# A change to a kernel

A Trainium2 kernel in Tile for eight cores. Each change is traced through the code before it is run; then its result is given, and at the end why.

## The inputs

From the reference program:

~~~python
D_MODEL = 1024
BATCH = 1
SEQ = 512
DEPTH = 2
GRID_W = 64
CTX_LEN = 256
HEAD_DIM = 64
MIX_W = D_MODEL
POOL_W = MIX_W // 4
POOL_WINDOWS = (2, 4, 8, 16)
POOL_GW = POOL_W // len(POOL_WINDOWS)
ATT_W = MIX_W // 2
ATT_HEADS = ATT_W // HEAD_DIM
ATT_KV_HEADS = max(1, ATT_HEADS // 4)
ATT_GROUP = ATT_HEADS // ATT_KV_HEADS
ATT_KV_W = ATT_KV_HEADS * HEAD_DIM
WINDOW = 128
ATT_BLOCK = 128
HG_VW = MIX_W - POOL_W - ATT_W
HG_HEADS = HG_VW // HEAD_DIM
HG_DK = HEAD_DIM
HG_DV = HEAD_DIM
HG_KW = HG_HEADS * HG_DK
HG_CHUNK = 64
IN_SIZES = (POOL_W, ATT_W, ATT_KV_W, ATT_KV_W, HG_KW, HG_KW, HG_KW, HG_VW, HG_VW)
IN_W = sum(IN_SIZES)
D_FF = 4 * D_MODEL
ROPE_BASE = 10000.0
EPS = 1e-6
NEG_BIG = -1e30
kernel_name = "hybrid_pool_swa_hgrn2_prefix_dit"
_drawn_inputs = setup_float32
def setup_float32(seed: int = 0) -> dict:
    key = jax.random.key(0)
    ks = jax.random.split(key, 20)
    nrm = lambda k, shape, s: jax.random.normal(k, shape, jnp.float32) * s
    return {
        'x': nrm(ks[0], (BATCH, SEQ, D_MODEL), 1.0),
        'c': nrm(ks[1], (BATCH, D_MODEL), 1.0),
        'ctx': nrm(ks[2], (BATCH, CTX_LEN, D_MODEL), 1.0),
        'c_ctx': nrm(ks[3], (D_MODEL,), 1.0),
        'w_ada': nrm(ks[4], (DEPTH, D_MODEL, 6 * D_MODEL), D_MODEL ** -0.5),
        'b_ada': nrm(ks[5], (DEPTH, 6 * D_MODEL), 0.02),
        'norm1_w': 1.0 + nrm(ks[6], (DEPTH, D_MODEL), 0.1),
        'w_in': nrm(ks[7], (DEPTH, D_MODEL, IN_W), D_MODEL ** -0.5),
        'pool_w': nrm(ks[8], (DEPTH, len(POOL_WINDOWS), POOL_GW, POOL_GW), POOL_GW ** -0.5),
        'pool_scale': 1.0 + nrm(ks[9], (DEPTH, POOL_W), 0.1),
        'attn_sink': nrm(ks[10], (DEPTH, ATT_HEADS), 0.5),
        'hg_lower': nrm(ks[11], (DEPTH, 2, HG_KW), 0.5),
        'hg_norm_w': 1.0 + nrm(ks[12], (DEPTH, HG_DV), 0.1),
        'w_out': nrm(ks[13], (DEPTH, MIX_W, D_MODEL), MIX_W ** -0.5),
        'norm2_w': 1.0 + nrm(ks[14], (DEPTH, D_MODEL), 0.1),
        'w_mlp1': nrm(ks[15], (DEPTH, D_MODEL, D_FF), D_MODEL ** -0.5),
        'w_mlp2': nrm(ks[16], (DEPTH, D_FF, D_MODEL), D_FF ** -0.5),
        'final_norm_w': 1.0 + nrm(ks[17], (D_MODEL,), 0.1),
    }
def setup_float32(seed=0):
    import zlib
    import numpy as np
    out = dict(_drawn_inputs(seed))
    spreads = {}
    factors = {'attn_sink': 8.0, 'hg_lower': 8.0}
    for name, (base, spread) in spreads.items():
        noise = np.random.default_rng([zlib.crc32(name.encode()), seed]).standard_normal(out[name].shape)
        drawn = base * np.exp(spread * noise) if base else spread * noise
        out[name] = __import__('jax').numpy.asarray(drawn.astype(out[name].dtype))
    for name, factor in factors.items():
        out[name] = (out[name] * factor).astype(out[name].dtype)
    return out
def setup_inputs():
    return {k: jnp.asarray(v).astype(jnp.bfloat16) for k, v in setup_float32(0).items()}
~~~

## The kernel

This version passes the check below.

~~~python
from concourse import mybir, bass
import numpy as np
import ml_dtypes
AF = mybir.ActivationFunctionType
ALU = mybir.AluOpType
AX = mybir.AxisListType
BF = mybir.dt.bfloat16
F32 = mybir.dt.float32
U16 = mybir.dt.uint16
G8 = [list(range(8))]
ALL = ("core_a", "core_b", "hbm")
EPS = 1e-6
CH = 32
BIG = 1e36
def input_shard_spec():
    return {
        "x": (None, ALL, None),
        "ctx": (None, ALL, None),
        "w_ada": (None, None, ALL),
        "b_ada": (None, ALL),
        "w_mlp1": (None, None, ALL),
        "w_mlp2": (None, ALL, None),
        "attn_sink": (None, ALL),
        "hg_lower": (None, None, ("core_a", "core_b")),
        "pool_scale": (None, ALL),
    }
def _bf16_consts():
    parts = {}
    i = np.arange(128)
    parts["avg"] = np.full((128, 128), 1.0 / 128)
    parts["mprev"] = np.where(i[None, :] >= i[:, None], 0.0, -1e30)
    parts["mnext"] = np.where(i[None, :] <= i[:, None], 0.0, -1e30)
    rot = np.zeros((128, 128))
    for o in range(128):
        if o % 32 < 16:
            rot[o + 16, o] = -1.0
        else:
            rot[o - 16, o] = 1.0
    parts["rot"] = rot
    sel = np.zeros((128, 4, 64))
    for t in range(4):
        for p in range(128):
            sel[p, t, t * 16 + p % 16] = 1.0
    parts["sel"] = sel.reshape(128, 256)
    parts["ones64"] = np.full((128, 32), 1.0 / 64)
    vm = np.zeros((128, 4, 32))
    for p in range(128):
        vm[p, p // 32, :] = 1.0
    parts["vmask"] = vm.reshape(128, 128)
    n = 512
    inv = 10000.0 ** (-np.arange(0, 32, 2, dtype=np.float64) / 32)
    pos = np.arange(n)
    ar = (pos // 64)[None, :] * inv[:, None]
    ac = (pos % 64)[None, :] * inv[:, None]
    ang = np.concatenate([ar, ar, ac, ac], 0)
    sc = np.concatenate([np.full(64, 0.125), np.ones(64)])[:, None]
    parts["cos"] = np.concatenate([np.cos(ang)] * 2, 0) * sc
    parts["sin"] = np.concatenate([np.sin(ang)] * 2, 0) * sc
    off, o, arrs = {}, 0, []
    for k, v in parts.items():
        off[k] = (o, v.shape[1])
        o += v.shape[1]
        arrs.append(v)
    return np.concatenate(arrs, 1).astype(ml_dtypes.bfloat16), off
def _f32_consts():
    mf = np.zeros((128, 128), np.float32)
    mb = np.zeros((128, 128), np.float32)
    hf = np.zeros((128, 8), np.float32)
    for t in range(128):
        mid = t // CH * CH + CH // 2
        if t >= mid:
            mf[mid:t + 1, t] = 1.0
            mb[mid:t, t] = -1.0
        else:
            mf[t + 1:mid, t] = -1.0
            mb[t:mid, t] = 1.0
        hf[t, t // (CH // 2)] = 1.0
    return np.concatenate([mf, mb, hf], 1)
def _mask_consts():
    s = np.arange(128)[:, None]
    t = np.arange(128)[None, :]
    same = s // CH == t // CH
    return np.stack([same & (s <= t), same & (s >= t)], 1).astype(np.uint16).reshape(128, 256)
def _bands():
    out = np.zeros((4, 128, 5, 128))
    s = np.arange(128)[:, None]
    t = np.arange(128)[None, :]
    for g, w in enumerate((2, 4, 8, 16)):
        h = w // 2
        eye = (s == t)
        inw = (s >= t - h) & (s < t + h)
        out[g, :, 0] = inw / w - eye
        cf = np.minimum(t + h, 1 << 30) - np.maximum(t - h, 0)
        out[g, :, 1] = inw / cf - eye
        cl = np.minimum(t + h, 128) - (t - h)
        out[g, :, 2] = inw / cl - eye
        out[g, :, 3] = ((s - 128 >= t - h) & (s - 128 < t + h)) / w
        out[g, :, 4] = ((s + 128 >= t - h) & (s + 128 < t + h)) / w
    return out.reshape(4, 128, 640).astype(ml_dtypes.bfloat16)
def kernel(tc, ins, outs):
    nc = tc.nc
    act, dve, pool_e, pe = nc.scalar, nc.vector, nc.gpsimd, nc.tensor
    pid = nc.sync.partition_id()
    act.preload_act_table_set("natural_log_exp_and_others")
    with tc.sbuf_pool(name="sb", bufs=1) as sb, tc.psum_pool(name="ps", bufs=1) as ps:
        cnt = [0]
        inlayer = [None]
        def T(shape, dt=BF, name="t", tag=None, bufs=None):
            cnt[0] += 1
            if tag is None:
                if inlayer[0] is None:
                    tag = "%s_%d" % (name, cnt[0])
                else:
                    base = name if name != "t" else "%s_%s_%s" % (name, "x".join(map(str, shape)), "f" if dt == F32 else "b")
                    n = inlayer[0].get(base, 0)
                    inlayer[0][base] = n + 1
                    tag = "%s_%d" % (base, n)
            return sb.tile(shape, dt, name=tag if inlayer[0] is None else "%s_%d" % (name, cnt[0]), tag=tag, bufs=bufs)
        def P1():
            return ps.tile([128, 512], F32, name="p1", tag="p1", bufs=2)
        def P2():
            return ps.tile([128, 1024], F32, name="p2", tag="p2", bufs=2)
        junk = ps.tile([128, 512], F32, name="junk", tag="junk", bufs=1)
        def dep(a, b):
            tc.add_manual_dep(a.ins, b.ins.name, mybir.DependencyInfo(mybir.DependencyClass.Sync, mybir.DependencyReason.DATA), reason="paced")
        def warm(n, after, src=None):
            with tc.high_priority(offset=-3000):
                for _ in range(n):
                    r = cb[:, 0:512] if src is None else src
                    m = pe.matmul(junk[:, 0:r.shape[1]], lhsT=ident, rhs=r, start=True, stop=True)
                    dep(m, after)
        gate_inst = [None]
        def ld(out, in_):
            i = nc.sync.dma_start(out=out, in_=in_)
            if gate_inst[0] is not None:
                dep(i, gate_inst[0])
        wada0 = T([128, 8, 768], name="wada", tag="wada")
        def ld_wada(w, l, j):
            ld(w[:, :, j * 256:(j + 1) * 256], ins["w_ada"][l, :, j * 256:(j + 1) * 256].rearrange("(k p) c -> p k c", p=128))
        ld_wada(wada0, 0, 0)
        Vc = T([16, 128])
        ld(Vc[0:8], ins["c"][0, :].rearrange("(k p) -> k p", p=128))
        ld(Vc[8:16], ins["c_ctx"][:].rearrange("(k p) -> k p", p=128))
        id_d = nc.inline_tensor(np.eye(128).astype(ml_dtypes.bfloat16), name="idc")
        idt = T([128, 128])
        ld(idt[:], id_d[:, :])
        ident = idt[:]
        xb = T([96, 1024], name="xb", tag="gm")
        ld(xb[0:64], ins["x"][0])
        ld(xb[64:96], ins["ctx"][0])
        ld_wada(wada0, 0, 1)
        ld_wada(wada0, 0, 2)
        cbn, off = _bf16_consts()
        cb_d = nc.inline_tensor(cbn, name="cbc")
        cb = T([128, cbn.shape[1]])
        def C(n):
            return cb[:, off[n][0]:off[n][0] + off[n][1]]
        wada = [wada0]
        Vn = T([44, 128])
        ld(Vn[0:12], ins["b_ada"][:, :].rearrange("l (j p) -> (l j) p", p=128))
        ld(Vn[12:28], ins["norm1_w"][:, :].rearrange("l (j p) -> (l j) p", p=128))
        ld(Vn[28:44], ins["norm2_w"][:, :].rearrange("l (j p) -> (l j) p", p=128))
        VT = T([128, 44], F32)
        def load_ada1():
            w = T([128, 8, 768], name="wada", tag="wada")
            for j in range(3):
                ld_wada(w, 1, j)
            wada.append(w)
        Wqk, Wn, Wg, Wo, W1, W2 = [], [], [], [], [], []
        sinkT, plw, vecs_in = [], [], []
        def col(l, o, n):
            return ins["w_in"][l][:, bass.ds(o, n)].rearrange("(k p) c -> p k c", p=128)
        def load_qk(l):
            a = T([128, 8, 128], name="wqk", tag="wqk")
            ld(a[:, :, 0:64], col(l, pid * 64 + 256, 64))
            ld(a[:, :, 64:128], col(l, (pid // 4) * 64 + 768, 64))
            Wqk.append(a)
        def load_in(l):
            wi = ins["w_in"][l]
            if l == 1:
                load_qk(l)
            b = T([128, 8, 352], name="wn", tag="wn")
            for i, (o, n) in enumerate(((1024, 64), (1280, 64), (1536, 64))):
                ld(b[:, :, i * 64:(i + 1) * 64], col(l, (pid // 2) * 64 + o, 64))
            ld(b[:, :, 192:224], col(l, pid * 32 + 1792, 32))
            ld(b[:, :, 224:288], col(l, (pid // 4) * 64 + 896, 64))
            ld(b[:, :, 288:352], col(l, (pid // 2) * 64, 64))
            Wn.append(b)
        def load_g(l):
            wi = ins["w_in"][l]
            g = T([128, 8, 256], name="wg", tag="wg")
            ld(g[:], wi[:, 2048:2304].rearrange("(k p) c -> p k c", p=128))
            Wg.append(g)
            s = T([128, 1])
            ld(s[:], ins["attn_sink"][l:l + 1, :].to_broadcast([128, 1]))
            pw = T([64, 32])
            ld(pw[:], ins["pool_w"][l, bass.ds(pid // 2, 1), :, bass.ds((pid % 2) * 32, 32)].rearrange("g c d -> (g c) d"))
            sc = T([32, 1])
            ld(sc[:], ins["pool_scale"][l, :].rearrange("(p o) -> p o", o=1))
            h = T([128, 1])
            for i in range(2):
                ld(h[i * 64:(i + 1) * 64], ins["hg_norm_w"][l, :].rearrange("(p o) -> p o", o=1))
            f = T([128, 4], F32, tag="vec%d" % l)
            vecs_in.append((sc, h))
            sinkT.append((f, s))
            plw.append(pw)
        def prep(l, after):
            sc, h = vecs_in[l]
            f = sinkT[l][0]
            dep(dve.tensor_copy(f[0:32, 2:3], sc[:]), after)
            dep(dve.tensor_copy(f[:, 3:4], h[:]), after)
        def load_out(l):
            o = T([128, 8, 1024], name="wo", tag="wo")
            wo = ins["w_out"][l]
            ld(o[0:64], wo[256:768, :].rearrange("(r p) c -> p r c", p=64))
            ld(o[64:96], wo[768:1024, :].rearrange("(r p) c -> p r c", p=32))
            ld(o[96:128], wo[0:256, :].rearrange("(r p) c -> p r c", p=32))
            Wo.append(o)
        def load_mlp(l):
            a = T([128, 8, 512], name="w1", tag="w1")
            ld(a[:], ins["w_mlp1"][l].rearrange("(k p) c -> p k c", p=128))
            b = T([128, 4, 1024], name="w2", tag="w2")
            ld(b[:], ins["w_mlp2"][l].rearrange("(k p) c -> p k c", p=128))
            W1.append(a), W2.append(b)
        cf = T([128, 264], F32)
        cf_d = nc.inline_tensor(_f32_consts(), name="cfc")
        mk = T([128, 2, 128], U16)
        mk_d = nc.inline_tensor(_mask_consts(), name="mkc")
        bd = T([128, 5, 128])
        bd_d = nc.inline_tensor(_bands(), name="bdc")
        hl = T([128, 2, 2, 64])
        def load_consts():
            ld(cb[:], cb_d[:, :])
            ld(cf[:], cf_d[:, :])
            ld(mk[:].rearrange("p a b -> p (a b)"), mk_d[:, :])
            ld(bd[:].rearrange("p a b -> p (a b)"), bd_d[bass.ds(pid // 2, 1), :, :].rearrange("g p f -> (g p) f"))
            ld(hl[:].rearrange("p a b c -> p (a b c)"), ins["hg_lower"][:, :, :].rearrange("a b c -> (a b c)")[None, :].to_broadcast([128, 256]))
        load_qk(0)
        AT = T([128, 2, 6, 128], name="AT")
        pool_e.memset(AT[:], 0.0)
        mallT = [T([128, 8, 12], name="mall") for _ in range(2)]
        hTl = [T([128, 8, 512], name="hTl") for _ in range(2)]
        hTc = [T([128, 8, 256], name="hTc") for _ in range(2)]
        mix = [T([128, 8, 96], name="mix"), T([128, 8, 64], name="mix")]
        rsl = [T([128, 4, 1024], name="rsl")] * 2
        rsc = T([128, 2, 1024], name="rsc")
        fin = hTl[0]
        shared = [t[:] for t in mallT + hTl + hTc + mix + [rsl[0], rsc]]
        with tc.collective(replica_groups=G8, shared_outs=shared, sems=28) as cc:
            sems = list(cc.sems)
            def bcast(dst, src, **kw):
                s = sems.pop()
                inc = cc.remote_dma_broadcast_einops(dst, src, remote_sem=s, **kw)
                return lambda: cc.wait_inc(s, inc, acquire=[dst])
            def AG(dst, src):
                return bcast(dst, src, repeat="R p f -> S p R f")
            def AGT2(dst, src):
                ws = [bcast(dst[:, 4 * i:4 * i + 4].rearrange("p k (r t) -> p k r t", r=8), src[:, 4 * i:4 * i + 4], repeat="R p k t -> S p k R t") for i in range(2)]
                return lambda: [w() for w in ws]
            def AGT(dst, src):
                return bcast(dst[:].rearrange("p k (r t) -> p k r t", r=8), src[:], repeat="R p k t -> S p k R t")
            def sigm(r, z, tmp):
                act.activation(tmp, z, AF.Exp, scale=-1.0)
                act.activation(tmp, tmp, AF.Ln, bias=1.0)
                act.activation(r, tmp, AF.Exp, scale=-1.0)
            cz = T([128, 16], F32)
            ct = T([128, 16], F32)
            sil = T([128, 2, 8])
            vp = P1()
            pe.matmul(vp[:, 0:16], lhsT=Vc[:], rhs=ident[0:16, 0:16], start=True, stop=True)
            dve.tensor_scalar(cz[:], vp[:, 0:16], -43.0, None, ALU.max)
            sigm(ct[:], cz[:], ct[:])
            dve.tensor_tensor(sil[:].rearrange("p a b -> p (a b)"), cz[:], ct[:], ALU.mult)
            def vecs():
                vp = P1()
                pe.matmul(vp[:, 0:44], lhsT=Vn[:], rhs=ident[0:44, 0:44], start=True, stop=True)
                dve.tensor_copy(VT[:], vp[:, 0:44])
            bT = [VT[:, 0:6], VT[:, 6:12]]
            nw = [[VT[:, 12 + 8 * l:20 + 8 * l], VT[:, 28 + 8 * l:36 + 8 * l]] for l in range(2)]
            def ada_mm(l, p, js):
                for j in js:
                    for k in range(8):
                        pe.matmul(p[:, j * 2:(j + 1) * 2], lhsT=wada[l][:, k, j * 128:(j + 1) * 128], rhs=sil[:, :, k], start=(k == 0), stop=(k == 7))
            def ada(l, p=None):
                if p is None:
                    p = P1()
                    ada_mm(l, p, range(6))
                m = T([128, 6, 2], name="mT")
                r = dve.tensor_tensor(m[:], p[:, 0:12].rearrange("p (j c) -> p j c", c=2), bT[l][:, :, None].to_broadcast([128, 6, 2]), ALU.add)
                w = AG(mallT[l][:], m[:].rearrange("p j c -> p (j c)"))
                return w, r
            def ada_post(l):
                m = mallT[l][:].rearrange("p r (j c) -> p (r j) c", c=2)
                r = {}
                for i in range(2):
                    A = T([128, 8, 2], F32)
                    B = T([128, 8, 2], F32)
                    dve.scalar_tensor_tensor(A[:], m[:, (3 * i + 1) * 8:(3 * i + 2) * 8, :], 1.0, nw[l][i][:, :, None].to_broadcast([128, 8, 2]), ALU.add, ALU.mult)
                    dve.tensor_copy(B[:], m[:, 3 * i * 8:(3 * i + 1) * 8, :])
                    r["A%d" % i], r["B%d" % i] = A, B
                return r
            def ada_gate(l, r, i):
                m = mallT[l][:].rearrange("p r (j c) -> p (r j) c", c=2)
                sec = m[:, (3 * i + 2) * 8:(3 * i + 3) * 8, :]
                gm = T([128, 8, 96], name="gm", tag="gm")
                pool_e.tensor_copy(gm[:, :, 0:64], sec[:, :, 0:1].to_broadcast([128, 8, 64]))
                pool_e.tensor_copy(gm[:, :, 64:96], sec[:, :, 1:2].to_broadcast([128, 8, 32]))
                g = T([96, 1024], name="gate", tag="gate%d" % i)
                for hf in range(2):
                    p = P1()
                    for k in range(4):
                        pe.matmul(p[0:96, k * 128:(k + 1) * 128], lhsT=gm[:, hf * 4 + k, :], rhs=ident, start=True, stop=True)
                    act.copy(g[:, hf * 512:(hf + 1) * 512], p[0:96])
                r["G%d" % i] = g
            gate_mm = [None]
            xr = T([96, 1024], F32, name="xr")
            xn = T([96, 1024], name="xn")
            st = T([96, 8], F32, name="st")
            epst = T([128, 1], F32)
            dve.memset(epst[:], EPS)
            def sqsum(a, b, hf):
                cs = slice(hf * 512, (hf + 1) * 512)
                act.activation(xn[a:b, cs], xr[a:b, cs], AF.Square, scale=1.0 / 32, accum_out=st[a:b, hf:hf + 1])
            def rstd_fin(a, b):
                dve.tensor_tensor(st[a:b, 2:3], st[a:b, 0:1], st[a:b, 1:2], ALU.add)
                act.activation(st[a:b, 3:4], st[a:b, 2:3], AF.Ln, bias=epst[a:b])
                act.activation(st[a:b, 4:5], st[a:b, 3:4], AF.Exp, scale=-0.5)
            def xnorm(a, b):
                for hf in range(2):
                    cs = slice(hf * 512, (hf + 1) * 512)
                    dve.tensor_scalar(xn[a:b, cs], xr[a:b, cs], st[a:b, 4:5], None, ALU.mult)
            def modT(a, b, A, B, c):
                n = b - a
                p = P1()
                h = T([128, 8, n], name="hown")
                for k in range(8):
                    pe.matmul(p[:, k * n:(k + 1) * n], lhsT=xn[a:b, k * 128:(k + 1) * 128], rhs=ident[a:b, a:b], start=True, stop=True)
                pv = p[:, 0:8 * n].rearrange("p (k t) -> p k t", k=8)
                if A is None:
                    act.copy(h[:], pv)
                    return h
                hm_ = T([128, 8, n], name="hmod", tag="hmod%d" % n)
                dve.tensor_tensor(hm_[:], pv, A[:, :, c:c + 1].to_broadcast([128, 8, n]), ALU.mult)
                dve.tensor_tensor(h[:], hm_[:], B[:, :, c:c + 1].to_broadcast([128, 8, n]), ALU.add)
                return h
            def resid(p, a, b, G):
                for hf in range(2):
                    cs = slice(hf * 512, (hf + 1) * 512)
                    ty = T([96, 512], F32, name="ty", tag="ty%d" % hf)
                    dve.tensor_tensor(ty[a:b], p[hf][a:b, :], G[a:b, cs], ALU.mult)
                    dve.tensor_tensor(xr[a:b, cs], xr[a:b, cs], ty[a:b], ALU.add)
                    sqsum(a, b, hf)
            act.activation(xn[:], xb[:], AF.Square, scale=1.0 / 32, accum_out=st[:, 0:1])
            act.activation(st[:, 3:4], st[:, 0:1], AF.Ln, bias=epst[0:96])
            act.activation(st[:, 4:5], st[:, 3:4], AF.Exp, scale=-0.5)
            for hf in range(2):
                cs = slice(hf * 512, (hf + 1) * 512)
                dve.tensor_scalar(xn[:, cs], xb[:, cs], st[:, 4:5], None, ALU.mult)
            vecs()
            adp = P1()
            ada_mm(0, adp, range(4))
            dve.tensor_copy(xr[:], xb[:])
            raw_l = modT(0, 64, None, None, 0)
            wl = AGT(hTl[0], raw_l)
            raw_c = modT(64, 96, None, None, 1)
            wc = AGT(hTc[0], raw_c)
            ada_mm(0, adp, range(4, 6))
            w, gate_inst[0] = ada(0, adp)
            warm(11, gate_inst[0], wada[0][:, 0, 0:512])
            load_in(0)
            load_consts()
            load_g(0)
            gate_inst[0] = None
            w()
            mods = [ada_post(0), None]
            md = mods[0]
            wl()
            wc()
            for k in range(8):
                dve.tensor_scalar(hTl[0][:, k, :], hTl[0][:, k, :], md["A0"][:, k, 0:1], md["B0"][:, k, 0:1], ALU.mult, ALU.add)
            for k in range(8):
                dve.tensor_scalar(hTc[0][:, k, :], hTc[0][:, k, :], md["A0"][:, k, 1:2], md["B0"][:, k, 1:2], ALU.mult, ALU.add)
            own_l = T([128, 8, 64])
            own_c = T([128, 8, 32])
            for o, rw, c in ((own_l, raw_l, 0), (own_c, raw_c, 1)):
                n = 64 if c == 0 else 32
                pool_e.tensor_tensor(o[:], rw[:], md["A0"][:, :, c:c + 1].to_broadcast([128, 8, n]), ALU.mult)
                pool_e.tensor_tensor(o[:], o[:], md["B0"][:, :, c:c + 1].to_broadcast([128, 8, n]), ALU.add)
            for l in range(2):
                inlayer[0] = {}
                ctxq = l == 0
                nt = 96 if ctxq else 64
                md = mods[l]
                def gates():
                    gp = P1()
                    for m in range(2):
                        for k in range(8):
                            pe.matmul(gp[:, m * 96:m * 96 + 64], lhsT=Wg[l][:, k, m * 128:(m + 1) * 128], rhs=own_l[:, k, :], start=(k == 0), stop=(k == 7))
                        if ctxq:
                            for k in range(8):
                                pe.matmul(gp[:, m * 96 + 64:m * 96 + 96], lhsT=Wg[l][:, k, m * 128:(m + 1) * 128], rhs=own_c[:, k, :], start=(k == 0), stop=(k == 7))
                    gz = T([128, 2, nt], F32, name="gz")
                    gr = T([128, 2, nt], F32, name="gr")
                    gs = T([128, 8, nt], name="gs")
                    dve.tensor_scalar(gz[:], gp[:, 0:192].rearrange("p (m t) -> p m t", m=2)[:, :, 0:nt], -43.0, None, ALU.max)
                    sigm(gr[:], gz[:], gr[:])
                    dve.scalar_tensor_tensor(gz[:], gz[:], sinkT[l][0][:, 3:4], gr[:], ALU.mult, ALU.mult)
                    for r in range(8):
                        q = (r % 4) * 32
                        pool_e.tensor_copy(gs[64:96, r, :], gz[q:q + 32, r // 4, :])
                    ada_gate(l, md, 0)
                    ada_gate(l, md, 1)
                    return gs
                if l == 1:
                    prep(1, gate_mm[0])
                    gs = gates()
                    wl()
                HL, HC = hTl[0], hTc[0]
                qkl = P1()
                for k in range(8):
                    first_mm = pe.matmul(qkl[:], lhsT=Wqk[l][:, k, :], rhs=HL[:, k, :], start=(k == 0), stop=(k == 7))
                    if k == 0:
                        gate_inst[0] = first_mm
                sv, inlayer[0] = inlayer[0], None
                if l == 0:
                    load_out(0)
                load_mlp(l)
                if l == 0:
                    load_ada1()
                gate_inst[0] = None
                inlayer[0] = sv
                qb = T([128, 512], name="qb")
                qbi = act.copy(qb[:], qkl[:])
                rp = P1()
                pe.matmul(rp[:], lhsT=C("rot"), rhs=qb[:], start=True, stop=True)
                t1 = T([128, 512])
                t2 = T([128, 512])
                dve.tensor_tensor(t1[:], qb[:], C("cos"), ALU.mult)
                dve.tensor_tensor(t2[:], rp[:], C("sin"), ALU.mult)
                qT = T([64, 512], name="qT")
                kT = T([64, 512], name="kT")
                dve.tensor_tensor(qT[:], t1[0:64], t2[0:64], ALU.add)
                dve.tensor_tensor(kT[:], t1[64:128], t2[64:128], ALU.add)
                zc = T([128, 6, 192], F32, name="zc", tag="x8")
                nat = T([128, 6, 160], name="nat")
                def proj_pair(g):
                    p = P2()
                    for i in range(2):
                        ti = 2 * g + i
                        for k in range(8):
                            if ti < 2:
                                lh = HC[:, k, ti * 128:(ti + 1) * 128]
                            else:
                                lh = HL[:, k, (ti - 2) * 128:(ti - 1) * 128]
                            pe.matmul(p[:, i * 512:i * 512 + 352], lhsT=lh, rhs=Wn[l][:, k, :], start=(k == 0), stop=(k == 7))
                    pv = p[:].rearrange("p (t c) -> p t c", t=2)
                    sl = slice(2 * g, 2 * g + 2)
                    dve.tensor_scalar(zc[:, sl, :], pv[:, :, 0:192], -43.0, None, ALU.max)
                    act.copy(nat[:, sl, :], pv[:, :, 192:352])
                sg = T([128, 6, 192], F32, name="sg", tag="x4b")
                tmp = T([128, 6, 192], F32, name="tmp", tag="x4c")
                hq = T([128, 6, 64], name="hq")
                kk = T([128, 6, 128], name="kk")
                qt = T([128, 6, 2, 64], name="qt")
                kt = T([128, 6, 2, 64], name="kt")
                vb = T([128, 6, 4, 32], name="vb")
                ZT = T([128, 6, 2, 128], name="ZT")
                Hs = T([128, 48], F32, name="Hs")
                U = T([128, 32, 24], F32, name="U", tag="x2")
                if l == 1:
                    gg = T([128, 6, 128], F32, name="gg")
                    lb = T([128, 2, 64], F32)
                    oml = T([128, 2, 64], F32)
                    dep(dve.tensor_tensor(lb[:], hl[:, 1], hl[:, 0], ALU.subtract), qbi)
                    dve.tensor_scalar(lb[:], lb[:], -43.0, None, ALU.max)
                    sigm(lb[:], lb[:], oml[:])
                    dve.tensor_scalar(oml[:], lb[:], -1.0, 1.0, ALU.mult, ALU.add)
                gsgn = -1.0 if l == 0 else 1.0
                rslot = {0: 0, 1: 16, 2: 8}
                last_k = [None]
                def hg_group(g):
                    sl = slice(2 * g, 2 * g + 2)
                    act.activation(tmp[:, sl], zc[:, sl], AF.Exp, scale=-1.0)
                    act.activation(tmp[:, sl], tmp[:, sl], AF.Ln, bias=1.0)
                    warm(2, act.activation(sg[:, sl], tmp[:, sl], AF.Exp, scale=-1.0))
                    dve.tensor_tensor(hq[:, sl], zc[:, sl, 0:64], sg[:, sl, 0:64], ALU.mult)
                    if l == 0:
                        dve.tensor_scalar(kk[:, sl], sg[:, sl, 64:192], -1.0, 1.0, ALU.mult, ALU.add)
                        gsrc = tmp[:, sl, 64:192]
                    else:
                        fv = sg[:, sl, 64:192]
                        bc = lambda a: a[:].rearrange("p a b -> p (a b)")[:, None, :].to_broadcast([128, 2, 128])
                        dve.tensor_tensor(fv, fv, bc(oml), ALU.mult)
                        dve.tensor_tensor(fv, fv, bc(lb), ALU.add)
                        dve.tensor_scalar(kk[:, sl], fv, -1.0, 1.0, ALU.mult, ALU.add)
                        act.activation(gg[:, sl], fv, AF.Ln)
                        gsrc = gg[:, sl]
                    pool_e.tensor_tensor(vb[:, sl], nat[:, sl, None, 0:32].to_broadcast([128, 2, 4, 32]), C("vmask").rearrange("p (c v) -> p c v", c=4)[:, None, :, :].to_broadcast([128, 2, 4, 32]), ALU.mult)
                    ep = P1()
                    epv = ep[:, 0:256].rearrange("p (d t c) -> p d t c", d=2, t=2)
                    for d in range(2):
                        pe.matmul(ep[:, d * 128:(d + 1) * 128], lhsT=cf[:, d * 128:(d + 1) * 128], rhs=gsrc[:, :, d * 64:(d + 1) * 64], start=True, stop=True)
                    for i in range(2):
                        pe.matmul(ep[:, 256 + i * 8:256 + (i + 1) * 8], lhsT=gsrc[:, i, :], rhs=cf[:, 256:264], start=True, stop=True)
                    eq = T([128, 2, 2, 64], F32, name="eq", tag="eq", bufs=2)
                    ek = T([128, 2, 2, 64], F32, name="ek", tag="ek", bufs=2)
                    act.activation(ek[:], epv.rearrange("p d t c -> p t d c"), AF.Exp, scale=-gsgn)
                    act.activation(eq[:], epv.rearrange("p d t c -> p t d c"), AF.Exp, scale=gsgn)
                    ki = dve.scalar_tensor_tensor(kt[:, sl].rearrange("p t d c -> p (t d c)"), ek[:].rearrange("p t d c -> p (t d c)"), BIG, kk[:, sl].rearrange("p t c -> p (t c)"), ALU.min, ALU.mult)
                    warm(2, ki)
                    last_k[0] = ki
                    for d in range(2):
                        dve.scalar_tensor_tensor(qt[:, sl, d, :], eq[:, :, d, :], BIG, hq[:, sl, :], ALU.min, ALU.mult)
                    up = P1()
                    for i in range(2):
                        pe.matmul(up[:, i * 128:(i + 1) * 128], lhsT=kt[:, 2 * g + i].rearrange("p d c -> p (d c)"), rhs=vb[:, 2 * g + i].rearrange("p c v -> p (c v)"), start=True, stop=True)
                    rs_ = rslot[g]
                    dve.tensor_copy(Hs[0:64, 16 * g:16 * g + 16], ep[0:64, 256:272])
                    dve.tensor_copy(Hs[64:128, 2 * rs_:2 * rs_ + 16], ep[64:128, 256:272][:, ::-1])
                    uv = up[:, 0:256].rearrange("p (c v) -> p v c", v=32)
                    act.copy(U[0:64, :, 8 * g:8 * g + 8], uv[0:64])
                    act.copy(U[64:128, :, rs_:rs_ + 8], uv[64:128][:, :, ::-1])
                    if ctxq or g > 0:
                        zp = P1()
                        for i in range(2):
                            pe.matmul(zp[:, i * 256:i * 256 + 128], lhsT=qt[:, 2 * g + i].rearrange("p d c -> p (d c)"), rhs=ident, start=True, stop=True)
                            pe.matmul(zp[:, i * 256 + 128:i * 256 + 256], lhsT=kt[:, 2 * g + i].rearrange("p d c -> p (d c)"), rhs=ident, start=True, stop=True)
                        act.copy(ZT[:, sl].rearrange("p t a b -> p (t a b)"), zp[:])
                        aps = [P1(), P1()]
                        for i in range(2):
                            for d in range(2):
                                r = slice(d * 64, d * 64 + 64)
                                pe.matmul(aps[d][:, i * 128:(i + 1) * 128], lhsT=ZT[r, 2 * g + i, 1, :], rhs=ZT[r, 2 * g + i, 0, :], start=True, stop=True)
                        for d in range(2):
                            dve.copy_predicated(AT[:, d, sl], mk[:, None, d, :].to_broadcast([128, 2, 128]), aps[d][:, 0:256].rearrange("p (t s) -> p t s", t=2))
                def qk_ctx():
                    qkc = P1()
                    for k in range(8):
                        pe.matmul(qkc[:, 0:256], lhsT=Wqk[l][:, k, :], rhs=HC[:, k, :], start=(k == 0), stop=(k == 7))
                    kcT = T([64, 256], name="kcT")
                    dve.tensor_copy(kcT[:], qkc[64:128, 0:256])
                    qcT = None
                    if ctxq:
                        qcT = T([64, 256], name="qcT")
                        dve.tensor_scalar(qcT[:], qkc[0:64, 0:256], 0.125, None, ALU.mult)
                    return kcT, qcT
                msrc = T([128, 8, nt], name="msrc")
                hm = T([128, 8], F32)
                sinkf, sinkb = sinkT[l]
                def att(i, qsrc, blocks, dst):
                    n = len(blocks)
                    w_ = n * 128
                    sp = P2()
                    for j, (ka, m, va) in enumerate(blocks):
                        o = sp[:, j * 128:(j + 1) * 128]
                        pe.matmul(o, lhsT=qsrc, rhs=ka, start=True, stop=m is None)
                        if m is not None:
                            pe.matmul(o, lhsT=ident, rhs=m, start=False, stop=True)
                    pe.matmul(sp[:, w_:w_ + 1], lhsT=C("avg"), rhs=sinkb[:], start=True, stop=True)
                    warm(1, dve.reduce_max(hm[:, i:i + 1], sp[:, 0:w_ + 1], axis=AX.X, negate=True))
                    den = T([128, 2], F32)
                    PW = T([128, 648], name="PW", tag="PW", bufs=3)
                    PT_ = T([128, 640], name="PT", tag="PT", bufs=2)
                    act.activation(PW[:, 0:w_ + 1], sp[:, 0:w_ + 1], AF.Exp, bias=hm[:, i:i + 1], accum_out=den[:, 0:1])
                    warm(1, dve.reciprocal(den[:, 1:2], den[:, 0:1]))
                    dve.tensor_scalar(PW[:, 0:w_], PW[:, 0:w_], den[:, 1:2], None, ALU.mult)
                    tp = ps.tile([128, 512], F32, name="pt", tag="pt", bufs=1)
                    tb = tp[:, 0:320].bitcast(BF)
                    for j in range(n):
                        pe.transpose(tb[:, j * 128:(j + 1) * 128], PW[:, j * 128:(j + 1) * 128], ident)
                    if i % 2:
                        act.copy(PT_[:, 0:w_], tb[:, 0:w_])
                    else:
                        dve.tensor_copy(PT_[:, 0:w_], tb[:, 0:w_])
                    op_ = P1()
                    for j, (ka, m, va) in enumerate(blocks):
                        pe.matmul(op_[0:64, 0:128], lhsT=va, rhs=PT_[:, j * 128:(j + 1) * 128], start=(j == 0), stop=(j == n - 1))
                    return dve.tensor_copy(dst, op_[0:64, 0:128].rearrange("p (s t) -> p s t", t=dst.shape[2]))
                def att_lat(t):
                    bl = list(cblk)
                    if t > 0:
                        bl.append((kT[:, (t - 1) * 128:t * 128], C("mprev"), nat[:, 2 + t - 1, 32:96]))
                    bl.append((kT[:, t * 128:(t + 1) * 128], None, nat[:, 2 + t, 32:96]))
                    if t < 3:
                        bl.append((kT[:, (t + 1) * 128:(t + 2) * 128], C("mnext"), nat[:, 2 + t + 1, 32:96]))
                    att(t, qT[:, t * 128:(t + 1) * 128], bl, msrc[0:64, 2 * t:2 * t + 2, 0:64])
                def hg_out(tiles, cs):
                    op = P1()
                    for n, ti in enumerate(tiles):
                        o = op[0:32, n * 128:(n + 1) * 128]
                        va = nat[:, ti, 0:32]
                        pe.matmul(o, lhsT=va, rhs=AT[:, 0, ti, :], start=True, stop=False)
                        pe.matmul(o, lhsT=va, rhs=AT[:, 1, ti, :], start=False, stop=False)
                        for c in range(4):
                            pe.matmul(op[0:32, n * 128 + c * 32:n * 128 + (c + 1) * 32], lhsT=ST[:, ti * 4 + c, :], rhs=ZT[:, ti, 0, c * 32:(c + 1) * 32], start=False, stop=(c == 3))
                    act.copy(msrc[64:96, :, cs], op[0:32, 0:len(tiles) * 128].rearrange("p (s t) -> p s t", s=8))
                def pool_mix(tiles, cs):
                    dp = P1()
                    last = len(tiles) - 1
                    N = len(tiles) * 128
                    for n, ti in enumerate(tiles):
                        o = dp[0:64, n * 128:(n + 1) * 128]
                        dk = 1 if n == 0 else (2 if n == last else 0)
                        seq = [(ti, dk)]
                        if n > 0:
                            seq.append((ti - 1, 3))
                        if n < last:
                            seq.append((ti + 1, 4))
                        for i, (s, k) in enumerate(seq):
                            pe.matmul(o, lhsT=nat[:, s, 96:160], rhs=bd[:, k, :], start=(i == 0), stop=(i == len(seq) - 1))
                    dT = T([64, N])
                    act.copy(dT[:], dp[0:64, 0:N])
                    yp = P1()
                    pe.matmul(yp[0:32, 0:N], lhsT=plw[l][:], rhs=dT[:], start=True, stop=True)
                    dve.tensor_scalar(msrc[96:128, :, cs], yp[0:32, 0:N].rearrange("p (s t) -> p s t", s=8), sinkf[0:32, 2:3], None, ALU.mult)
                proj_pair(1)
                hg_group(1)
                proj_pair(2)
                hg_group(2)
                if l == 1:
                    wc()
                proj_pair(0)
                kcT, qcT = qk_ctx()
                cblk = [(kcT[:, j * 128:(j + 1) * 128], None, nat[:, j, 32:96]) for j in range(2)]
                hg_group(0)
                if l == 0:
                    prep(l, last_k[0])
                    gs = gates()
                att_lat(0)
                att_lat(1)
                Fs = T([128, 24], F32)
                dve.memset(Fs[:], 0.0)
                dve.tensor_tensor(Fs[:, 0:23], Hs[:, 1:47:2], Hs[:, 2:48:2], ALU.add)
                FF = T([128, 32, 24], F32, name="FF", tag="x4")
                act.activation(FF[:], Fs[:, None, :].to_broadcast([128, 32, 24]), AF.Exp, scale=gsgn)
                dve.memset(FF[:, :, 23:24], 0.0)
                S0 = T([128, 32, 24])
                dve.tensor_tensor_scan(S0[:].rearrange("p v c -> p (v c)"), U[:].rearrange("p v c -> p (v c)"), FF[:].rearrange("p v c -> p (v c)"), 0.0, ALU.add, ALU.mult)
                ST = T([128, 24, 32])
                pool_e.memset(ST[:, 0:8], 0.0)
                dve.tensor_copy(ST[0:64, 1:24].rearrange("p c v -> p v c"), S0[0:64, :, 0:23])
                dve.tensor_copy(ST[64:128, 0:7].rearrange("p c v -> p v c"), S0[64:128, :, 0:7][:, :, ::-1])
                dve.tensor_copy(ST[64:128, 8:24].rearrange("p c v -> p v c"), S0[64:128, :, 7:23][:, :, ::-1])
                pool_mix(range(2, 6), slice(0, 64))
                att_lat(2)
                if ctxq:
                    pool_mix(range(2), slice(64, 96))
                att_lat(3)
                hg_out(range(2, 6), slice(0, 64))
                if ctxq:
                    for t in range(2):
                        if t == 1:
                            hg_out(range(2), slice(64, 96))
                        att(4 + t, qcT[:, t * 128:(t + 1) * 128], cblk, msrc[0:64, 4 * t:4 * t + 4, 64:96])
                wm = bcast(mix[l][:], msrc[:], rearrange="R P S F -> S P R F")
                if l == 0:
                    sv, inlayer[0] = inlayer[0], None
                    load_in(1)
                    load_g(1)
                    inlayer[0] = sv
                    w, _ = ada(1)
                wm()
                if l == 1:
                    fnw = T([64, 1024], name="fnw", tag="x4")
                    ld(fnw[:], ins["final_norm_w"][:][None, :].to_broadcast([64, 1024]))
                MX = mix[l]
                h8 = slice(64, 96)
                sq = T([128, 8, nt], name="sq")
                warm(3, dve.tensor_tensor(sq[h8], MX[h8], MX[h8], ALU.mult))
                mp = P1()
                sqv = sq[h8].rearrange("p (h e) t -> p h e t", e=2)
                for e in range(2):
                    pe.matmul(mp[h8, 0:4 * nt], lhsT=C("ones64")[h8], rhs=sqv[:, :, e, :], start=(e == 0), stop=(e == 1))
                rs = T([128, 4, nt], F32, name="rs")
                act.activation(rs[h8], mp[h8, 0:4 * nt].rearrange("p (h t) -> p h t", h=4), AF.Ln, bias=epst[h8])
                rb = T([128, 4, nt], name="rb")
                warm(2, act.activation(rb[h8], rs[h8], AF.Exp, scale=-0.5))
                g4 = gs[h8].rearrange("p (h e) t -> p h e t", e=2)
                mg = T([128, 8, nt], name="mg")
                dve.tensor_tensor(mg[h8], MX[h8], gs[h8], ALU.mult)
                dve.tensor_tensor(MX[h8].rearrange("p (h e) t -> p h e t", e=2), mg[h8].rearrange("p (h e) t -> p h e t", e=2), rb[h8, :, None, :].to_broadcast([32, 4, 2, nt]), ALU.mult)
                yp = [P1(), P1()]
                for hf in range(2):
                    for r in range(8):
                        pe.matmul(yp[hf][0:nt, :], lhsT=MX[:, r, :], rhs=Wo[l][:, r, hf * 512:(hf + 1) * 512], start=(r == 0), stop=(r == 7))
                resid(yp, 0, nt, md["G0"])
                rstd_fin(0, nt)
                xnorm(0, nt)
                own2 = modT(0, 64, md["A1"], md["B1"], 0)
                wl = AGT2(hTl[1], own2)
                if ctxq:
                    own2c = modT(64, 96, md["A1"], md["B1"], 1)
                    wc = AGT(hTc[1], own2c)
                    w()
                    mods[1] = ada_post(1)
                def mlp1(H, n, nsl):
                    N = 8 * n
                    hid = T([128, 4, nsl, 8, 16], name="hid", tag="x4b" if nsl == 4 else "hidc")
                    pts = [P2(), P2()] if nsl == 4 else None
                    if nsl == 4:
                        for kh in range(2):
                            for ft in range(4):
                                if kh == 1 and ft == 3:
                                    gate_mm[0] = mm
                                for k in range(4 * kh, 4 * kh + 4):
                                    mm = pe.matmul(pts[ft // 2][:, ft % 2 * 512:ft % 2 * 512 + 512], lhsT=W1[l][:, k, ft * 128:(ft + 1) * 128], rhs=H[:, k, :], start=(k == 0), stop=(k == 7))
                                    if k == 4 and ft == 0 and l == 0:
                                        gate_inst[0] = mm
                                        load_out(1)
                                        gate_inst[0] = None
                    for ft in range(4):
                        if nsl == 4:
                            p = pts[ft // 2][:, ft % 2 * 512:ft % 2 * 512 + 512]
                        else:
                            p = P1()[:, 0:N]
                            for k in range(8):
                                pe.matmul(p, lhsT=W1[l][:, k, ft * 128:(ft + 1) * 128], rhs=H[:, k, :], start=(k == 0), stop=(k == 7))
                        rl = T([128, N], name="rl", tag="rl%d" % N, bufs=2)
                        act.activation(rl[:], p, AF.Relu)
                        rv = rl[:].rearrange("p (r t a) -> p t r a", r=8, a=16)
                        dve.tensor_tensor(hid[:, ft], rv, rv, ALU.mult)
                    return hid
                def mlp2(hid, nsl, dst):
                    src = T([128, nsl, 1024], name="rssrc", tag="x8" if nsl == 4 else "x4")
                    ws = []
                    for t in range(nsl):
                        pp = P2() if nsl == 2 else None
                        for hf in range(2):
                            p = P1()[:] if nsl == 4 else pp[:, hf * 512:(hf + 1) * 512]
                            for ft in range(4):
                                pe.matmul(p, lhsT=hid[:, ft, t].rearrange("p r a -> p (r a)"), rhs=W2[l][:, ft, hf * 512:(hf + 1) * 512], start=(ft == 0), stop=(ft == 3))
                            if nsl == 4:
                                if hf == 0:
                                    act.copy(src[:, t, 0:512], p)
                                else:
                                    dve.tensor_copy(src[:, t, 512:1024], p)
                        if nsl == 2:
                            act.copy(src[:, t], pp[:])
                        ws.append(bcast(dst[:, t, :], src[:, t, :], rearrange="R (S a) c -> S (R a) c"))
                    return ws
                def rs_add(ws, dst, a, b, G):
                    n = b - a
                    for wt in ws:
                        wt()
                    p = [P1(), P1()]
                    for hf in range(2):
                        for t in range(len(ws)):
                            so = off["sel"][0] + t * 64
                            pe.matmul(p[hf][a:b, :], lhsT=cb[:, so:so + n], rhs=dst[:, t, hf * 512:(hf + 1) * 512], start=(t == 0), stop=(t == len(ws) - 1))
                    resid(p, a, b, G)
                    rstd_fin(a, b)
                wl()
                hid = mlp1(hTl[1], 64, 4)
                ws = mlp2(hid, 4, rsl[l])
                if ctxq:
                    wc()
                    hidc = mlp1(hTc[1], 32, 2)
                    rs_add(ws, rsl[l], 0, 64, md["G1"])
                    wsc = mlp2(hidc, 2, rsc)
                    xnorm(0, 64)
                    m1 = mods[1]
                    own_l = modT(0, 64, m1["A0"], m1["B0"], 0)
                    wl = AGT(hTl[0], own_l)
                    rs_add(wsc, rsc, 64, 96, md["G1"])
                    xnorm(64, 96)
                    own_c = modT(64, 96, m1["A0"], m1["B0"], 1)
                    wc = AGT(hTc[0], own_c)
                else:
                    rs_add(ws, rsl[l], 0, 64, md["G1"])
            inlayer[0] = None
            fo = T([128, 512], name="fo")
            for i in range(2):
                cs = slice(i * 512, (i + 1) * 512)
                hsl = slice(i * 64, (i + 1) * 64)
                dve.scalar_tensor_tensor(fo[hsl], xr[0:64, cs], st[0:64, 4:5], fnw[:, cs], ALU.mult, ALU.mult)
                wf = AG(fin[hsl], fo[hsl])
                wf()
                nc.sync.dma_start(out=outs[0][0][:, cs].rearrange("(r p) c -> p r c", p=64), in_=fin[hsl])
~~~

## The check

Each version is built for the chip and then run in the instruction-level simulator with its race detector on. The run must end, and the outputs must be finite and agree with the reference within bounds. A version can fail by a data race, a semaphore race, a deadlock, NaN or inf, wrong values, a read of memory that it has not written, or a refusal by the build. The simulator fills memory that was never written with NaN and refuses most reads of bytes that still belong to an earlier tile. Tile gives a tile its slot at its first write; tiles of one tag take their slots in the order in which the code first writes them, while other ready work may be reordered; a deadlock over slots is found when the kernel is built.

## Change 1, to the kernel above

~~~diff
--- before.py
+++ after.py
@@ -386,12 +386,14 @@
                 n = 64 if c == 0 else 32
                 pool_e.tensor_tensor(o[:], rw[:], md["A0"][:, :, c:c + 1].to_broadcast([128, 8, n]), ALU.mult)
                 pool_e.tensor_tensor(o[:], o[:], md["B0"][:, :, c:c + 1].to_broadcast([128, 8, n]), ALU.add)
+            nextl = {}
             for l in range(2):
-                inlayer[0] = {}
+                inlayer[0] = nextl
+                nextl = {}
                 ctxq = l == 0
                 nt = 96 if ctxq else 64
                 md = mods[l]
-                def gates():
+                def gates(l=l, md=md, nt=nt, ctxq=ctxq):
                     gp = P1()
                     for m in range(2):
                         for k in range(8):
@@ -412,8 +414,7 @@
                     ada_gate(l, md, 1)
                     return gs
                 if l == 1:
-                    prep(1, gate_mm[0])
-                    gs = gates()
+                    gs = gs_next
                     wl()
                 HL, HC = hTl[0], hTc[0]
                 qkl = P1()
@@ -534,7 +535,7 @@
                         for d in range(2):
                             dve.copy_predicated(AT[:, d, sl], mk[:, None, d, :].to_broadcast([128, 2, 128]), aps[d][:, 0:256].rearrange("p (t s) -> p t s", t=2))
                 def qk_ctx():
-                    qkc = P1()
+                    qkc = P2()
                     for k in range(8):
                         pe.matmul(qkc[:, 0:256], lhsT=Wqk[l][:, k, :], rhs=HC[:, k, :], start=(k == 0), stop=(k == 7))
                     kcT = T([64, 256], name="kcT")
@@ -572,10 +573,9 @@
                         act.copy(PT_[:, 0:w_], tb[:, 0:w_])
                     else:
                         dve.tensor_copy(PT_[:, 0:w_], tb[:, 0:w_])
-                    op_ = P1()
                     for j, (ka, m, va) in enumerate(blocks):
-                        pe.matmul(op_[0:64, 0:128], lhsT=va, rhs=PT_[:, j * 128:(j + 1) * 128], start=(j == 0), stop=(j == n - 1))
-                    return dve.tensor_copy(dst, op_[0:64, 0:128].rearrange("p (s t) -> p s t", t=dst.shape[2]))
+                        pe.matmul(tp[0:64, 384:512], lhsT=va, rhs=PT_[:, j * 128:(j + 1) * 128], start=(j == 0), stop=(j == n - 1))
+                    return dve.tensor_copy(dst, tp[0:64, 384:512].rearrange("p (s t) -> p s t", t=dst.shape[2]))
                 def att_lat(t):
                     bl = list(cblk)
                     if t > 0:
@@ -761,6 +761,10 @@
                     m1 = mods[1]
                     own_l = modT(0, 64, m1["A0"], m1["B0"], 0)
                     wl = AGT(hTl[0], own_l)
+                    prep(1, gate_mm[0])
+                    sv, inlayer[0] = inlayer[0], nextl
+                    gs_next = gates(1, m1, 64, False)
+                    inlayer[0] = sv
                     rs_add(wsc, rsc, 64, 96, md["G1"])
                     xnorm(64, 96)
                     own_c = modT(64, 96, m1["A0"], m1["B0"], 1)
~~~

### Trace

1. Hunks in order.
   - `nextl` dict: layer 1 takes tag counters from a dict that may be filled early. Touches SBUF tags such as `gz_0`, `gr_0`, `gs_0`.
   - `gates(l=l, md=md, nt=nt, ctxq=ctxq)`: parameters bound as defaults.
   - Layer 1 head: `prep` and `gates` removed, `gs = gs_next`.
   - `qkc = P2()`: moves from tag `p1` (2 slots of one bank) to `p2` (2 slots of two banks).
   - `att`: `op_` removed; the output goes to `tp[0:64, 384:512]`, tag `pt`, one slot.
   - Layer 0 tail: `prep(1, ...)` and `gates(1, m1, 64, False)` placed between `wl = AGT(hTl[0], own_l)` and `rs_add(wsc, rsc, 64, 96, md["G1"])`. Touches `p1`, `gm`, `gate0`, `gate1`, `vec1`, `wg`.

2. Tag counters. In layer 0, `gz` gets `gz_0`. The early call uses a fresh `nextl`, so layer 1's `gz` is also `gz_0`, [128,2,64] F32 after [128,2,96] F32. The slot takes the larger size. Layer 0's `gs` is last read by `dve.tensor_tensor(mg[h8], MX[h8], gs[h8], ALU.mult)`, far above the new call. At the loop head `inlayer[0] = nextl` keeps the counts, so a later layer 1 name does not restart at 0. These slots free in time.

3. Names and operands of the early call. `own_l` is a variable of `kernel`, rebound by `own_l = modT(0, 64, m1["A0"], ...)` just before; with `ctxq=False` the stale `own_c` is not read. `Wg[1]` and `sinkT[1]` come from `load_g(1)` in layer 0 before `wm()`. `sinkT[1][0][:, 3:4]` is written by `prep(1, gate_mm[0])`, which precedes the call, and `gate_mm[0]` was set by the latent `mlp1` at `kh == 1 and ft == 3`. `m1 = mods[1]` came from `ada_post(1)`, and `mallT[1]` was waited on by `w()` there. Every byte read has a writer first.

4. `qkc` on `p2`. The write order of `p2` is proj_pair(1), proj_pair(2), proj_pair(0), `qkc`, then `sp` of the first `att`. `qkc` takes the slot left by proj_pair(2), whose readers `zc` and `nat` need nothing later than that. `qkc[:, 0:256]` lies in the first bank, 1024 bytes. Its readers are `kcT` and, in layer 0, `qcT`, both printed beside it. Nothing loops back.

5. Attention output in the bank of `tp`. The transposes fill `tp[:, 0:320]` as bf16, bytes 0 to 1279; the output fills columns 384 to 511, bytes 1536 to 2047. Does the first matmul's start flag harm the transposed data? The Trainium skill's PSUM page says that clearing touches the written bits, not the data, and the transposes do not accumulate anyway. Could PE write this bank while ACT or DVE reads it? The matmul needs `PT_`, written by the copy out of `tb`, so it follows that read. The final `dve.tensor_copy(dst, ...)` follows the last matmul, and the next `att` needs the only `pt` slot, freed after that copy. With n = 5 in `att_lat(1)` and n = 2 in the context blocks, the order is the same. The bank is used serially.

6. The gate tiles. `ada_gate` writes `T([96, 1024], name="gate", tag="gate%d" % i)`, with no `bufs`, so the pool's `bufs=1` holds: one slot for `gate0`, one for `gate1`. For `gate0`, layer 0's tile is last read by `resid(yp, 0, nt, md["G0"])`, long before. The new `gate0` gets its slot.

7. For `gate1`, who still reads layer 0's tile? The latent `rs_add(ws, rsl[l], 0, 64, md["G1"])` stands before the new call. But `rs_add(wsc, rsc, 64, 96, md["G1"])` stands after it, and `md` there is still `mods[0]`: the parameter `md` inside `gates` does not rebind the outer name. So `resid` reads old `G1[64:96, cs]` after the code has written the new `gate1`. The old tile is released only after all its accessors, so the first write of the new one, `act.copy(g[:, hf * 512:(hf + 1) * 512], p[0:96])`, must wait for that context `resid`.

8. Can the scheduler simply run the context `rs_add` first? That depends on what it needs. It needs `p = [P1(), P1()]`, two `p1` tiles, and `p1` has two slots, first written in code order. The order from the new call on is: `gp`; `gate0` hf 0; `gate0` hf 1; `gate1` hf 0; `gate1` hf 1; then the two of `rs_add`.
   - `gp` frees after the `gz` tensor_scalar.
   - The two `gate0` tiles free after their ACT copies, since `gate0` is free.
   - `gate1` hf 0 and hf 1 then take both `p1` slots. Each is read only by the ACT copy into the new `gate1`.
   - `rs_add`'s first `p1` tile needs the slot of `gate1` hf 0. That slot frees after its copy into `gate1`; the copy needs old `gate1` released; the release needs `dve.tensor_tensor(ty[a:b], p[hf][a:b, :], G[a:b, cs], ALU.mult)`; that needs `rs_add`'s `p1` tile.

   The cycle is closed. No reordering of ready work opens it, because the `rs_add` tiles cannot be written ahead of the `gate1` ones in tag `p1`.

9. Did the earlier placement have this cycle? There `gates()` ran at the head of layer 1, after both `rs_add` calls of layer 0, so old `gate1` had no reader left to come. The move past the context `rs_add` is what creates it.

10. Remaining places. `gm` (tag `gm`, one slot): the second `ada_gate`'s pool copies wait only for the `gate0` transposing matmuls, so it moves. `own_l`'s `hown` slot is not reused before layer 1. The collective's semaphores are untouched, since no broadcast was added.

11. Weighing. The attention bank sharing, the `p2` move and the tag dict all close. The single-slot `gate1` tile, rewritten before its last reader in code, ties with the two `p1` slots into a cycle that holds on every schedule. A slot deadlock of this kind is found when the kernel is built, so the forecast is a deadlock there, before any value is computed.

Verdict before the run: it deadlocks (chance of passing: 4 in 100).

### Result

The version deadlocked.

~~~text
concourse.bass_interp.DeadlockException: Deadlock detected!
Tile gate_155_1312 (needed by I-1318, InstTensorCopy from kernel.py::313) is waiting for a slot of tag 'gate1' of pool 'sb' (bufs=1); all of that tag's slots are held by gate_84_628.
Tile p1_1327 (needed by I-1329, InstMatmult from kernel.py::749) is waiting for a slot of tag 'p1' (without tag= or offset=, a tile's tag is its name) of pool 'ps' (bufs=2); all of that tag's slots are held by p1_1313, p1_1319.
If the tiles on a line above must be live at the same time, raise bufs= for their tag or give some of them another tag.
Core 0, ins I-1330, InstMatmult from kernel.py::749 deadlocked waiting for instruction I-1329, InstMatmult from kernel.py::749 to start in instruction I-1330
Core 0, ins I-1331, InstMatmult from kernel.py::749 deadlocked waiting for instruction I-1329, InstMatmult from kernel.py::749 to start in instruction I-1331
Core 0, ins I-1334, InstTensorTensor from kernel.py::350 deadlocked waiting for instruction I-1330, InstMatmult from kernel.py::749 to complete in instruction I-1334
Core 0, ins I-1335, InstTensorTensor from kernel.py::351 deadlocked waiting for instruction I-1334, InstTensorTensor from kernel.py::350 to complete in instruction I-1335
Core 0, ins I-1336, InstActivation from kernel.py::323 deadlocked waiting for instruction I-1335, InstTensorTensor from kernel.py::351 to complete in instruction I-1336
Core 0, ins I-1338, InstTensorTensor from kernel.py::350 deadlocked waiting for instruction I-1332, InstMatmult from kernel.py::749 to complete in instruction I-1338
Core 0, ins I-1339, InstTensorTensor from kernel.py::351 deadlocked waiting for ins
~~~

## Trying a fix

Steps 7 and 8 found it: `gate_155_1312` is the new `gate1` tile, `gate_84_628` the old one, `p1_1327` is `rs_add`'s tile behind `p1_1313` and `p1_1319`. Layer 1's `gate1` must be written after the context `rs_add`; moving that call costs no SBUF.

~~~diff
--- before.py
+++ after.py
@@ -412,5 +412,6 @@
                         pool_e.tensor_copy(gs[64:96, r, :], gz[q:q + 32, r // 4, :])
                     ada_gate(l, md, 0)
-                    ada_gate(l, md, 1)
+                    if ctxq:
+                        ada_gate(l, md, 1)
                     return gs
                 if l == 1:
@@ -770,4 +771,5 @@
                     own_c = modT(64, 96, m1["A0"], m1["B0"], 1)
                     wc = AGT(hTc[0], own_c)
+                    ada_gate(1, m1, 1)
                 else:
                     rs_add(ws, rsl[l], 0, 64, md["G1"])
~~~

The early call now writes only `gate0`, whose old tile has no reader left. The context `rs_add` gets its two `p1` tiles, its `resid` ends the old `gate1`, and only then does the code write the new one. `G1` is in `mods[1]` before layer 1 reads it. No tile or tag count grows. What could remain is a fault in the shared `tp` bank or in `qkc` that the build's deadlock hid; both look serial. Chance of passing: 88 in 100.

The patched version passed the check.

The pass confirms the reordering cure, with the `tp` sharing and the `qkc` move in place; it tests no hunk alone, and the patched version was not run on a chip. The patch gives up preparing layer 1's `gate1` before the context `rs_add`. The forecast's "writes only `gate0`" holds among the gate tiles alone: the early call also writes `gz`, `gr`, `gs` and `gm`. The new call could also stand directly after that `rs_add`.

## Why change 1 failed

The deciding rule is given with the check: tiles of one tag are first written in code order, so the context `rs_add` cannot take `p1` ahead of gate halves written before it. In the kernel before the change, `gates()` ran at layer 1's head, already past both layer 0 `rs_add` calls, and that place protected the single `gate1` slot.

On a chip. The build stops while the instructions are being ordered, so no program exists and nothing reaches a chip.

The trace in hindsight. The forecast of a deadlock was right. Steps 7 and 8 decided it: one found the late reader of the old `G1`, the other counted the `p1` order up to it. The patched version keeps the attention output in `tp`, the `qkc` move and the early `gates` call, without its `gate1` part, and passes; this fits steps 2 to 5, which closed those doubts. No second fault showed.

To carry over. When a block that refills a single-slot tag moves earlier, look for readers of the old tile that are now written after it, and check whether those readers need slots of another tag that the moved block fills and cannot empty until the old tile is released.
